# A change to a kernel

A Trainium2 kernel in raw Bass. Each change is traced through the code before it is run; then its result is given, and at the end why.

## The inputs

From the reference program:

~~~python
D_MODEL = 1024
BATCH = 1
SEQ = 1024
DEPTH = 1
HEAD_DIM = 64
Q_BLOCK = 128
EPS = 1e-6
A_HEADS = 8
A_W = A_HEADS * HEAD_DIM
B_HEADS = 8
B_W = B_HEADS * HEAD_DIM
B_Q_RANK = 256
B_KV_RANK = 128
IDX_HEADS = 8
IDX_DIM = 32
IDX_TOPK_MAX = 256
C_GROUPS = ((128, 1), (512, 4), (2048, 16))
C_HEADS_PER_GROUP = 4
C_HEADS = C_HEADS_PER_GROUP * len(C_GROUPS)
C_W = C_HEADS * HEAD_DIM
IN_WIDTHS = (A_W, A_W, A_W, A_HEADS, A_W,
             B_Q_RANK, B_KV_RANK, IDX_DIM, IDX_HEADS, B_W,
             C_W, C_W, C_W, C_W,
             D_MODEL, D_MODEL, D_MODEL)
D_IN = sum(IN_WIDTHS)
kernel_name = "hybrid_fox_dsa_dilated_gated"
F32 = jnp.float32
_drawn_inputs = setup_inputs
def setup_inputs(seed: int = 0) -> dict:
    key = jax.random.key(seed)
    ks = jax.random.split(key, 16)
    nrm = lambda k, shape, fan_in: jax.random.normal(k, shape, F32) * (fan_in ** -0.5)
    return {
        "x": jax.random.normal(ks[0], (BATCH, SEQ, D_MODEL), F32),
        "norm_g": 1.0 + 0.05 * jax.random.normal(ks[1], (DEPTH, D_MODEL), F32),
        "w_in": nrm(ks[2], (DEPTH, D_MODEL, D_IN), D_MODEL),
        "b_forget": 1.0 + 0.5 * jax.random.normal(ks[3], (DEPTH, A_HEADS), F32),
        "g_cq": 1.0 + 0.05 * jax.random.normal(ks[4], (DEPTH, B_Q_RANK), F32),
        "w_uq": nrm(ks[5], (DEPTH, B_Q_RANK, B_W), B_Q_RANK),
        "w_uq_idx": nrm(ks[6], (DEPTH, B_Q_RANK, IDX_HEADS * IDX_DIM), B_Q_RANK),
        "g_ckv": 1.0 + 0.05 * jax.random.normal(ks[7], (DEPTH, B_KV_RANK), F32),
        "w_ukv": nrm(ks[8], (DEPTH, B_KV_RANK, 2 * HEAD_DIM), B_KV_RANK),
        "w_a": nrm(ks[9], (DEPTH, A_W, D_MODEL), A_W),
        "w_b": nrm(ks[10], (DEPTH, B_W, D_MODEL), B_W),
        "w_c": nrm(ks[11], (DEPTH, C_W, D_MODEL), C_W),
        "w_o": nrm(ks[12], (DEPTH, D_MODEL, D_MODEL), D_MODEL),
        "final_g": 1.0 + 0.05 * jax.random.normal(ks[13], (D_MODEL,), F32),
    }
def setup_inputs(seed=0):
    import zlib
    import numpy as np
    out = dict(_drawn_inputs(seed))
    spreads = {}
    factors = {'g_ckv': 6.884}
    for name, (base, spread) in spreads.items():
        noise = np.random.default_rng([zlib.crc32(name.encode()), seed]).standard_normal(out[name].shape)
        drawn = base * np.exp(spread * noise) if base else spread * noise
        out[name] = __import__('jax').numpy.asarray(drawn.astype(out[name].dtype))
    for name, factor in factors.items():
        out[name] = (out[name] * factor).astype(out[name].dtype)
    return out
~~~

## The kernel

This version passes the check below. Parts that the changes do not touch are left out, as marked.

~~~python
from contextlib import ExitStack
import numpy as np
import concourse.bass as bass
from concourse import mybir
P = 128
D = 1024
T = 1024
KC = D // P
TB = T // P
HALF = 512
HD = 64
A_HEADS, B_HEADS, C_HEADS, IDX_HEADS = 8, 8, 12, 8
# ... lines 13 to 23 left out
COL, at = {}, 0
# ... lines 25 to 30 left out
ACTF = mybir.ActivationFunctionType
# ... lines 32 to 34 left out
RATE_B = 0.84
# ... lines 36 to 38 left out
SHARES = 3
PW = 432
NCH = {"a": 4, "b": 4, "c": 6}
def c_slope(h):
    return float(np.float32(2.0 ** (-8.0 * (h + 1) / C_HEADS)))
def build_plan():
    plan, uses, blocks = [], [0] * 4, []
    count = {"ring": 0, "tp": 0, "hs": 0, "S": 0, "L": 0, "unit": 0, "z": 0, "zt": 0, "qk": 0}
    tiles, unit_of_tp, units_seen, last_split = {}, [], [], {}
# ... lines 48 to 50 left out
    def ring():
        count["ring"] += 1
        return use(2 + count["ring"] % 2)
    def nxt(name, n=1):
        count[name] += n
        return count[name] - n
    def step(kind, **kw):
        plan.append((kind, kw))
        return kw
# ... lines 60 to 77 left out
    def tile_pieces(kind, c, src, chunks=KC, parts=1, **kw):
        u = [use(0), use(1)]
        tiles[kind, c] = u
# ... lines 81 to 95 left out
        for base in range(0, chunks, 4):
            nk = min(4, chunks - base)
            last = base + nk == chunks
# ... lines 99 to 116 left out
    def pump(pieces):
        waiting = len(soon)
        owed[0] += pieces
        while owed[0] >= 1 and fill:
            owed[0] -= 1
            flush_later()
            try:
                next(fill[0])
            except StopIteration:
                fill.pop(0)
                owed[0] += 1
                continue
            while waiting and soon:
                waiting -= 1
                soon.pop(0)()
        while waiting and soon:
            waiting -= 1
            soon.pop(0)()
        if not fill:
            owed[0] = 0.0
    def flush():
        while fill:
            pump(1)
        flush_later()
        flush_soon()
    picking = [("bit", n) for n in range(32)] + [("bound", 0), ("above", 0), ("above", 1), ("count", 0), ("equal", 0), ("equal", 1)]
    picking += [(kind, i) for i in range(2, TB) for kind in ("ties", "mask")]
    def pick():
# ... lines 145 to 188 stand in the diff
                step("q_split", ch=x["ch"], half=1)
            if s < n and x["br"] == "b" and x["ch"] + 1 < NCH["b"] and x["b"] == 6:
                step("q_split", ch=x["ch"] + 1, half=0)
            if x["br"] == "b" and s == 0:
                next(fill[0])
                owed[0] = 0.5
            elif x["br"] != "b" and s >= n:
                pump(1 if s == n else 0)
# ... lines 197 to 209 stand in the diff
                    flush()
                    fill.extend(qkv(br, ch + 1) if ch + 1 < NCH[br] else after())
            def v_turns(ch=ch):
# ... lines 213 to 219 stand in the diff
                for h in range(2 * ch, 2 * ch + 2) if ch else ():
# ... lines 221 to 228 stand in the diff
        for half in range(2):
            step("share_turn", br=br, half=half, use=ring())
    def merge(br):
        n = NCH[br]
        early = EARLY if br == "a" else 0
        for c in range(early, n):
            for piece, _ in enumerate(tile_pieces("z" + br, c, "h", br=br)):
# ... lines 236 to 255 left out
    def turn_back(half, parts, free=None):
# ... lines 257 to 294 left out
    for parts in ((0, 1), (2, 3)):
# ... lines 296 to 358 left out
    step("phase", name="a")
    attend("a", lambda: [tile_pieces("ea", c, "h") for c in range(EARLY)] + [merge("a")])
    step("phase", name="b")
# ... lines 362 to 368 stand in the diff
    fill.append(merge("b"))
    flush()
    step("phase", name="o")
    first_wo = len(blocks)
    for half in range(2):
        for cc in range(KC):
            blocks.append(dict(kind="wo", nk=4, c=cc, half=half))
# ... lines 376 to 387 left out
    plan = ordered
    return plan, blocks, dict(unit_of_tp=unit_of_tp, units=units_seen, tiles=tiles, first_wo=first_wo)
def hybrid_layer_kernel(nc, x, norm_g, w_in, b_forget, g_cq, w_uq, w_uq_idx, g_ckv, w_ukv, w_a, w_b, w_c, w_o, final_g,
                        out):
    plan, blocks, info = build_plan()
    tiles, units = info["tiles"], info["units"]
    with ExitStack() as ctx:
        def sb(name, shape, dt=F32, es=ctx):
# ... lines 396 to 401 left out
        def at(kib, name, shape, dt=F32):
            with ExitStack() as es:
                if kib:
                    sb(name + "_below", [P, int(kib * 256)], F32, es)
                return sb(name, shape, dt, es)
# ... lines 407 to 422 left out
        Y = {"c": at(0, "yc", [P, 6, T]), "a": at(0, "ya", [P, 4, T]), "b": at(64, "yb", [P, 4, T])}
# ... lines 424 to 426 left out
        def by_turns(tiles, channels):
            return [tiles[ch % len(tiles)] for ch in range(channels)]
        k_c = [hi_lo(k, f"kc{k}") for k in (16, 88, 80)]
        Q = {"c": by_turns([hi_lo(k, f"qc{k}") for k in (24, 36)], NCH["c"]),
             "a": by_turns([hi_lo(k, f"qa{k}") for k in (80, 16)], NCH["a"])}
        K = {"c": [k_c[0], k_c[1], k_c[0], k_c[1], k_c[2],
                   (at(64, "kc_high", [P, T], F32R)[:], at(72, "kc_low", [P, T], F32R)[:])],
             "a": by_turns([hi_lo(k, f"ka{k}") for k in (88, 56)], NCH["a"])}
# ... lines 435 to 441 stand in the diff
        bits, cand, keep, pos, val, thr, over, above, carry, need = (state[:, i, :] for i in range(10))
        pos, val, thr, over, need = (t.bitcast(F32) for t in (pos, val, thr, over, need))
        bmc = at(62, "bmc", [P, 2, 2 * P])
        negc = [at(k, f"negc{k}", [P, T]) for k in (64, 48, 52)]
        khb, qb, srow = at(80, "khb", [P, 2, T], F32R), at(88, "qb", [P, 2, 2, HALF], F32R), at(76, "srow", [P, T])
        statT, natS = at(24, "statT", [8, 3, T]), at(36, "natS", [P, TB, 3, 2, 4])
# ... lines 448 to 464 left out
        share_b = sb("share_b", [P, SHARES, HALF])
        ident = sb("ident", [P, P])
        tri_b = sb("tri_b", [P, P], BF16)
# ... lines 468 to 475 left out
        top8 = sb("top8", [P, 8])
        nmax = sb("nmax", [P, 8])
        ssq = sb("ssq", [P, TB])
# ... lines 479 to 484 stand in the diff
        banks8 = [slot[0][:, 0:HALF], slot[0][:, HALF:T], slot[1][:, 0:HALF], slot[1][:, HALF:T],
                  bank[2][:], bank[3][:], bank[0][:], bank[1][:]]
        qb_dram = nc.dram_tensor("qb_scratch", [B_HEADS // 2, P, T], F32, kind="Internal").ap()
        kb_dram = nc.dram_tensor("kb_scratch", [P, 2, T], F32R, kind="Internal").ap()
        vb_dram = nc.dram_tensor("vb_scratch", [P, TB, HD], F32, kind="Internal").ap()
        share_dram = {br: nc.dram_tensor(f"share_scratch_{br}", [C_HEADS, T], F32, kind="Internal").ap() for br in "cab"}
        cum_dram = nc.dram_tensor("cum_scratch", [A_HEADS, T], F32, kind="Internal").ap()
# ... lines 492 to 498 left out
        bank_full = [sem(f"bank_full{i}") for i in range(4)]
        bank_free = [sem(f"bank_free{i}") for i in range(4)]
        slot_full, slot_free, logit_ready = sem("slot_full"), sem("slot_free"), sem("logit_ready")
# ... lines 502 to 511 left out
        cum_stored, negc_in = sem("cum_stored"), [sem(f"negc_in{i}") for i in range(4)]
# ... lines 513 to 518 left out
        bias_ready = sem("bias_ready")
# ... lines 520 to 529 left out
        def full(eng, u):
            eng.wait_ge(bank_full[u[0]], u[1] + 1)
        def freed(eng, u):
            eng.wait_ge(bank_free[u[0]], u[1] + 1)
        def claim(pe, u):
            if u[1]:
                pe.wait_ge(bank_free[u[0]], u[1])
# ... lines 537 to 545 left out
        def block_done(eng, n):
            if blocks[n]["last"]:
                full(eng, blocks[n]["done"])
            else:
                eng.wait_ge(w_used, sum(not b["last"] for b in blocks[:n + 1]))
        loads, arrived = [], [0] * RAW
        for n, b in enumerate(blocks):
            rows = slice(b.get("base", 0) * P, (b.get("base", 0) + b["nk"]) * P)
            kind, c = b["kind"], b["c"]
            def cols(w, col, width=P):
# ... lines 556 to 584 left out
        def logit_bias(u, hh):
            if u["br"] == "a":
                return negc[(2 * u["ch"] + hh) % 4][:, 0:u["W"]]
            if u["br"] == "b":
                return score_of(u["b"])
            return bmc[:, hh, 0:P] if u["ch"] // 2 == 2 else bmc[:, hh, 2 * P - u["W"]:2 * P]
        def stats_of(u, hh):
            if u["br"] == "c":
                h4 = 2 * (u["ch"] % 2) + hh
                return stat[:, u["ch"] // 2, u["b"], 0, h4:h4 + 1], stat[:, u["ch"] // 2, u["b"], 1, h4:h4 + 1]
            k, h = (u["L"] + hh) % 8, 2 * u["ch"] + hh
# ... lines 596 to 603 stand in the diff
        for kind, a in plan:
            steps.setdefault(kind, []).append(a)
        last_low = {"w" + br: max(z["hs"] for z in steps["z_split"] if z["br"] == br) + 1 for br in "cab"}
        mix_base = {"a": 0, "b": 2 * KC}
        b_low = max(r["hs"] for r in steps["back"] if r["part"] < 3) + 1
        last_S, last_pv, last_logit = {}, {}, {}
        for u in units:
            last_S[u["br"], u["ch"]] = last_slot(u)
            last_pv[u["br"], u["ch"]] = u["pv"]
            last_logit[u["br"], u["ch"]] = u["L"] + 1
        last_share_c = [a["zn"] for a in steps["z_product"] if a["br"] == "c"][-1]
        first_share_a = next(a["k"] for a in steps["share"] if a["br"] == "a")
        units_c = [u for u in units if u["br"] == "c"]
        stat_uses = [a["use"] for a in steps["stat_turn"]]
        def turned_room(eng, grp):
            if grp["tp"] >= PTS:
                full(eng, info["unit_of_tp"][grp["tp"] - PTS]["pv"])
# ... lines 621 to 634 left out
        def _(sp):
# ... lines 636 to 641 left out
            for j in range(4):
                for at_col, name, width in ((0, "cq", 384), (384, "kidx", 40), (424, "fa", 8)):
                    w = w_in[0, 2 * j * P:(2 * j + 2) * P, COL[name]:COL[name] + width].rearrange("(k p) c -> p k c", p=P)
                    sp.dma_start(pw_raw[:, 2 * j:2 * j + 2, at_col:at_col + width], w).then_inc(nat_in[j], 16)
# ... lines 646 to 666 left out
        def _(pool):
            g = nc.gpsimd
            chain = [0]
            def then(ins):
                chain[0] += 1
                ins.then_inc(pool_consts, 1)
                pool.wait_ge(pool_consts, chain[0])
# ... lines 674 to 701 left out
            for kind, a in plan:
                if kind == "phase":
# ... lines 704 to 714 left out
                    if a["name"] == "c":
                        bias = b_forget[0].rearrange("(o h) -> o h", o=1).to_broadcast([P, A_HEADS])
# ... lines 717 to 813 left out
        def _(pe):
# ... lines 815 to 819 left out
            for kind, a in plan:
# ... lines 821 to 878 left out
                elif kind == "gate_sums":
                    pe.wait_ge(gates_ready, 1)
                    for half, u in enumerate(a["u"]):
# ... lines 882 to 884 left out
                        ins.then_inc(bank_full[u[0]], 1)
                elif kind == "b_k":
                    pe.wait_ge(pw_low, 3)
                    for th, u in enumerate(a["u"]):
                        claim(pe, u)
                        ts = slice(th * HALF, (th + 1) * HALF)
                        split_product(bank[u[0]][:], ukv_hl[:, 0, 0:2, :], ukv_hl[:, 1, 0:2, :], ckv_hl[:, 0, ts],
                                      ckv_hl[:, 1, ts], True, True).then_inc(bank_full[u[0]], 1)
                elif kind == "b_v":
# ... lines 894 to 899 left out
                    ins.then_inc(bank_full[u[0]], 1)
                elif kind in ("b_q", "i_q"):
# ... lines 902 to 906 left out
                    ts, cols = slice(th * HALF, (th + 1) * HALF), slice(a["c"] * P, (a["c"] + 1) * P)
# ... lines 908 to 910 left out
                    ins.then_inc(bank_full[u[0]], 1)
                elif kind == "i_dots":
# ... lines 913 to 915 left out
                    if a["S"] >= 2:
                        pe.wait_ge(slot_free, a["S"] - 1)
# ... lines 918 to 920 left out
                    for i in a["rows"]:
                        W = (i + 1) * P
                        for c0 in range(0, W, HALF):
                            c1 = min(W, c0 + HALF)
# ... lines 925 to 927 left out
                    ins.then_inc(slot_full, 1)
                elif kind == "v_turn":
# ... lines 930 to 936 left out
                    ins.then_inc(bank_full[a["use"][0]], 1)
                elif kind == "logits":
                    br, W = a["br"], a["W"]
                    if br != "b" and a["b"] == 0:
                        for w in "qk":
                            for u in tiles[w + br, a["ch"]]:
# ... lines 943 to 948 left out
                    if br == "b":
                        tq = slice(a["b"] % 4 * P, (a["b"] % 4 + 1) * P)
                        qt, kt, first = (qb[:, a["b"] // 4, 0, :], qb[:, a["b"] // 4, 1, :]), (khb[:, 0, :], khb[:, 1, :]), 0
# ... lines 952 to 981 stand in the diff
                        first = a["b"] // 2 * 2
# ... lines 983 to 994 stand in the diff
                        pe.wait_ge(slot_free, units_c[-1]["S"] + 1)
                    for j in range(4):
                        b = 4 * a["half"] + j
                        ins = pe.transpose(bank[a["use"][0]][0:8, j * P:(j + 1) * P],
                                           stat[:, a["g"], b].rearrange("p a h -> p (a h)"), ident[:])
                    ins.then_inc(bank_full[a["use"][0]], 1)
                elif kind == "stat_back":
# ... lines 1002 to 1008 left out
                    ins.then_inc(bank_full[a["use"][0]], 1)
                elif kind == "share_turn":
# ... lines 1011 to 1018 left out
                    ins.then_inc(bank_full[a["use"][0]], 1)
                elif kind == "final":
                    pe.wait_ge(slot_free, a["S"])
                    for half in range(2):
# ... lines 1023 to 1026 left out
                        for cc, tb in order:
# ... lines 1028 to 1030 left out
                            if half == 0 and cc == 0 and tb >= 4:
                                b = (2, 3, 0, 1)[tb - 4]
                                pe.wait_ge(bank_free[b], a["uses"][b])
# ... lines 1034 to 1044 left out
        def _(act):
# ... lines 1046 to 1048 left out
            def then(ins):
                chain[0] += 1
                ins.then_inc(act_chain, 1)
                act.wait_ge(act_chain, chain[0])
# ... lines 1053 to 1071 left out
            for kind, a in plan:
# ... lines 1073 to 1079 left out
                elif kind == "x_norm":
# ... lines 1081 to 1083 left out
                    first, last = a["blocks"]
# ... lines 1085 to 1137 left out
                elif kind == "gate_sums":
                    for half, u in enumerate(a["u"]):
                        full(act, u)
                        A(f_cum[:, half * HALF:(half + 1) * HALF], bank[u[0]][0:A_HEADS, :], ACTF.Copy,
                          scale=-1.0).then_inc(bank_free[u[0]], 1)
                elif kind == "b_k":
                    for th, u in enumerate(a["u"]):
                        full(act, u)
                        A(iq_hl[1][:, 0, th * HALF:(th + 1) * HALF], bank[u[0]][:], ACTF.Copy).then_inc(high_ready, 1)
                elif kind == "b_v":
                    u = a["u"][0]
                    full(act, u)
                    A(v_st[:].rearrange("p b d -> p (b d)"), bank[u[0]][:], ACTF.Copy).then_inc(bank_free[u[0]], 1)
                elif kind == "q_split":
                    ch, half = a["ch"], a["half"]
                    act.wait_ge(qb_in[half], 16 * (ch + 1))
                    A(qb[:, half, 0, :], qb[:, half, 1, :].bitcast(F32), ACTF.Copy).then_inc(q_high, 1)
                elif kind in ("b_q", "i_q"):
                    c, th, u = a["c"], a["th"], a["u"]
                    if kind == "b_q":
# ... lines 1158 to 1161 left out
                        dst, scale, done_sem = bq_raw[:], qs[:, c:c + 1], bank_free[u[0]]
                    else:
                        if c:
                            act.wait_ge(kv_spilled, 32)
                        dst, scale, done_sem = iq_hl[c][:, 0, :], 1.0, high_ready
                    full(act, u)
                    A(dst[:, th * HALF:(th + 1) * HALF], bank[u[0]][:], ACTF.Copy, scale=scale).then_inc(done_sem, 1)
                elif kind == "i_dots":
                    act.wait_ge(slot_full, a["S"] + 1)
                    if a["n"] >= RELUS:
                        act.wait_ge(relu_used, a["n"] - RELUS + 1)
                    W = sum((i + 1) * P for i in a["rows"])
                    A(relu_t[:, a["n"] % RELUS, 0:W], slot[a["S"] % 2][:, 0:W], ACTF.Relu).then_inc(slot_free, 1)
                elif kind in ("qc", "qa", "kc", "ka", "vc", "va"):
                    br, what, th = kind[1], kind[0], a["th"]
                    if what == "v" and a["c"] and th == 0:
                        full(act, tiles["V" + br, a["c"] - 1, 1])
                    elif kind == "vc" and th == 0:
                        act.wait_ge(kv_spilled, 32)
                    elif what != "v" and a["c"] >= 2 and th == 0:
                        act.wait_ge(slot_full, last_S[br, a["c"] - 2] + 1)
                    elif br == "a" and a["c"] == 0 and th == 0:
                        act.wait_ge(slot_full, last_S["c", NCH["c"] - (1 if what == "v" else 2)] + 1)
# ... lines 1185 to 1193 left out
                    if what == "v":
                        ins.then_inc(bank_free[th], 1)
                    else:
                        ins.then_inc(qk_high, 1)
                elif kind == "v_turn":
# ... lines 1199 to 1202 left out
                    A(V[br][a["ch"] % 2][:, 4 * a["half"]:4 * a["half"] + 4, :].rearrange("p b c -> p (b c)"), bank[a["use"][0]][:],
                      ACTF.Copy).then_inc(bank_free[a["use"][0]], 1)
                elif kind == "logits":
                    if a["br"] == "c" and a["b"] == 0:
                        g = a["ch"] // 2
                        if a["ch"]:
                            act.wait_ge(logit_ready, last_logit["c", a["ch"] - 1] + 1)
                        else:
                            act.wait_ge(pool_consts, 12)
                        m = band if g < 2 else pairs
                        for hh in range(2):
                            A(bmc[:, hh, 0:m.shape[1]], m, ACTF.Copy,
# ... lines 1215 to 1227 stand in the diff
                    for grp in u["groups"][a["groups"]]:
                        b = grp["use"][0]
                        n = len(grp["parts"])
                        full(act, grp["use"])
                        turned_room(act, grp)
                        A(PT[u["br"]][:, grp["tp"] % PTS, 0:n, :].rearrange("p c q -> p (c q)"), bank[b][:, 0:n * P],
                          ACTF.Copy).then_inc(bank_free[b], 1)
# ... lines 1235 to 1241 stand in the diff
                    elif br == "c" and ch // 2 == 1:
# ... lines 1243 to 1249 stand in the diff
                        W = P * (j + 3)
                        A(idle_out[:, 0:W], score_of(j + 2), ACTF.Sign, bias=cand[:, j:j + 1].bitcast(F32), scale=-1.0,
                          accum_out=val[:, j:j + 1]).then_inc(act_counted, 1)
                        counted += 1
                        act.wait_ge(act_counted, counted)
                elif kind == "stat_turn":
                    if a["half"] == 0:
                        full(act, a["use"])
                        y, src = stat_rows(a)
                        A(y, src, ACTF.Copy).then_inc(bank_free[a["use"][0]], 1)
                elif kind == "stat_back":
                    full(act, a["use"])
                    A(natS[:].rearrange("p i g a h -> p (i g a h)"), bank[a["use"][0]][:, 0:TB * 24],
                      ACTF.Copy).then_inc(bank_free[a["use"][0]], 1)
                    act.wait_ge(share_diff, 1)
                    A(eS[:], eS[:], ACTF.Exp).then_inc(share_exp, 1)
                elif kind == "share_turn":
                    full(act, a["use"])
                    n = C_HEADS if a["br"] == "c" else A_HEADS
                    A(share_rows[a["br"]][0:n, a["half"] * HALF:(a["half"] + 1) * HALF], bank[a["use"][0]][0:n, :],
                      ACTF.Copy).then_inc(share_rows_full, 1)
                    act.wait_ge(share_rows_full, 2 * "cab".index(a["br"]) + a["half"] + 1)
                    act.sem_inc(bank_free[a["use"][0]], 1)
                elif kind == "z":
                    br, c, th = a["br"], a["c"], a["th"]
                    full(act, a["u"][th])
                    if a["held"] is not None:
                        act.wait_ge(low_ready, a["held"] + 1)
                    A(tm[:, 2 * th, :], bank[th][:], ACTF.Tanh, scale=0.5).then_inc(z_tanh, 1)
                elif kind == "z_early":
# ... lines 1280 to 1284 left out
                    A(tm_early[:, th, :], bank[th][:], ACTF.Tanh, scale=0.5).then_inc(z_tanh, 1)
                elif kind == "z_split":
                    th = a["th"]
                    act.wait_ge(z_mul, a["zn"] + 1)
                    A(YH[a["br"]][:, a["c"], th * HALF:(th + 1) * HALF], tm[:, 2 * th + 1, :], ACTF.Copy).then_inc(high_ready, 1)
                elif kind == "g":
# ... lines 1291 to 1298 left out
                    A(gate_of(br, c, th), bank[th][:], ACTF.Tanh, scale=0.5).then_inc(bank_free[th], 1)
                elif kind == "m_split":
# ... lines 1301 to 1304 left out
                    A(hs[:, 0, cc, :], mT[:, cc, :], ACTF.Copy, scale=0.25).then_inc(m_high, 1)
                elif kind == "final":
                    for cc in range(KC):
                        if cc >= KC - 2:
                            A(hs[:, 0, cc, :], mT[:, cc, :], ACTF.Copy, scale=0.25).then_inc(m_high, 1)
# ... lines 1310 to 1312 left out
                    for b in range(TB):
                        act.wait_ge(o_free, b + 1)
                        A(junk_o[:, 0:HALF], xo[b][:, 0:HALF], ACTF.Square, accum_out=top8[:, b:b + 1]).then_inc(o_ssq_first, 1)
                        act.wait_ge(res_ready, b + 1)
                        A(junk_o[:, HALF:D], xo[b][:, HALF:D], ACTF.Square, accum_out=ssq[:, b:b + 1]).then_inc(o_ssq, 1)
# ... lines 1318 to 1322 left out
        def _(dve):
# ... lines 1324 to 1326 left out
            def then(ins):
                chain[0] += 1
                ins.then_inc(dve_chain, 1)
                dve.wait_ge(dve_chain, chain[0])
# ... lines 1331 to 1343 left out
            def next_bit(n):
                if n == 0:
                    dve.wait_ge(pool_causal, PICKS)
                    for j in range(PICKS):
                        W = P * (j + 3)
# ... lines 1349 to 1362 left out
            def count(j, op):
                W = P * (j + 3)
# ... lines 1365 to 1373 left out
            for kind, a in plan:
# ... lines 1375 to 1382 left out
                elif kind == "x_norm":
# ... lines 1384 to 1387 left out
                    first, last = a["blocks"]
# ... lines 1389 to 1439 left out
                elif kind == "x_turn":
# ... lines 1441 to 1447 left out
                    ins.then_inc(bank_free[b], 1)
# ... lines 1449 to 1455 left out
                elif kind == "gates":
                    dve.wait_ge(bias_in, 16)
                    v.tensor_tensor(f_sum[:], fnat, f_bias[:, 0:1, :].to_broadcast([P, TB, A_HEADS]), ALU.add).then_inc(
# ... lines 1459 to 1462 left out
                elif kind == "gate_sums":
                    for u in a["u"]:
                        freed(dve, u)
                    v.tensor_tensor_scan(f_cum[:], f_cum[:], f_cum[:], 0.0, ALU.add, ALU.max).then_inc(cum_ready, 1)
                elif kind in ("qc", "kc", "qa", "ka"):
# ... lines 1468 to 1474 left out
                    v.scalar_tensor_tensor(to, src, SCALE if kind[0] == "q" else 1.0, was.bitcast(F32),
                                           ALU.mult, ALU.subtract).then_inc(bank_free[th], 1)
                elif kind == "b_k":
# ... lines 1478 to 1481 left out
                    for th, u in enumerate(a["u"]):
                        dve.wait_ge(low_ready, a["hs"] + th + 1)
                        dve.sem_inc(bank_free[u[0]], 1)
# ... lines 1485 to 1489 left out
                elif kind == "i_q":
# ... lines 1491 to 1495 left out
                    dve.sem_inc(bank_free[u[0]], 1)
                elif kind == "i_dots":
                    dve.wait_ge(slot_free, a["S"] + 1)
# ... lines 1499 to 1501 left out
                    for i in a["rows"]:
                        W, w = (i + 1) * P, wnat[:, i, a["h"]:a["h"] + 1]
# ... lines 1504 to 1506 left out
                        else:
                            ins = v.scalar_tensor_tensor(score_of(i), part, w, score_of(i), ALU.mult, ALU.add)
                        to += W
                    ins.then_inc(relu_used, 1)
                    if a["h"] == IDX_HEADS - 1:
                        dve.wait_ge(relu_used, a["n"] + 1)
                        dve.sem_inc(score_done, len(a["rows"]))
                elif kind == "logits":
                    for hh in range(2):
                        slope = 2.0 ** (-(2 * a["ch"] + hh + 1)) if a["br"] == "b" else 1.0
                        s, o = slot_of(a, hh)
                        dve.wait_ge(slot_full, s + 1)
                        if a["br"] == "a" and a["b"] == 0:
                            dve.wait_ge(negc_in[(2 * a["ch"] + hh) % 4], 16 * (a["ch"] // 2 + 1))
                        if a["br"] == "c" and a["b"] == 0:
                            dve.wait_ge(bias_ready, 2 * a["ch"] + hh + 1)
                        if a["br"] == "a":
                            diagonal = o[:, a["W"] - P:a["W"]]
                            then(v.tensor_tensor(diagonal, diagonal, tri_b[:], ALU.add))
                        v.tensor_tensor_reduce(o, o, logit_bias(a, hh), -slope, 0.0, ALU.add, ALU.min,
                                               stats_of(a, hh)[0]).then_inc(logit_ready, 1)
                elif kind == "bit":
                    next_bit(a["n"])
                    dve.wait_ge(cand_ready, a["n"] + 1)
                    for j in range(PICKS):
                        if j not in BY_ACT:
                            then(count(j, ALU.is_lt))
                elif kind == "bound":
                    next_bit(32)
                    then(v.tensor_scalar(above, bits, 0xFFFF, None, ALU.bitwise_and))
                    then(v.tensor_scalar(above, above, 1.0, None, ALU.add))
# ... lines 1538 to 1560 left out
                elif kind == "ties":
                    i, j, W = a["n"], a["n"] - 2, P * (a["n"] + 1)
# ... lines 1563 to 1566 left out
                elif kind == "mask":
                    i, j, W = a["n"], a["n"] - 2, P * (a["n"] + 1)
# ... lines 1569 to 1573 left out
                elif kind == "stat_turn":
                    if a["half"] == 1:
                        full(dve, a["use"])
                        y, src = stat_rows(a)
                        v.tensor_copy(y, src).then_inc(bank_free[a["use"][0]], 1)
                elif kind == "stat_back":
                    freed(dve, a["use"])
                    nm = [natS[:, :, g, 0, :] for g in range(3)]
                    dn = [natS[:, :, g, 1, :] for g in range(3)]
# ... lines 1583 to 1682 left out
def kernel(**inputs):
# ... lines 1684 to 1689 left out
    for name in _INS:
        a = _np.ascontiguousarray(inputs[name])
        arrays[f"in_{name}_dram"] = a
        args.append(nc.dram_tensor(f"in_{name}_dram", a.shape, _mybir.dt.from_np(a.dtype), kind="ExternalInput").ap())
    for i, (shape, dtype) in enumerate(_OUTS):
        dt = _mybir.dt.from_np(_np.dtype(dtype))
        args.append(nc.dram_tensor(f"out_{i}_dram", shape, dt, kind="ExternalOutput").ap())
# ... lines 1697 to 1699 left out
~~~

## The check

Each version is built for the chip and then run in the instruction-level simulator with its race detector on. The run must end, and the outputs must be finite and agree with the reference within bounds. A version can fail by a data race, a semaphore race, a deadlock, NaN or inf, wrong values, a read of memory that it has not written, or a refusal by the build. The simulator fills memory that was never written with NaN and refuses most reads of bytes that still belong to an earlier tile.

## Change 1, to the kernel above

~~~diff
--- before.py
+++ after.py
@@ -145,44 +145,53 @@
         if picking:
             kind, n = picking.pop(0)
             step(kind, n=n)
-    def pair_run(units, before, rate):
-        n = len(units)
+    def pair_run(runs, before, rate):
+        n = len(runs)
         defer[0] = True
         for s in range(n + 2):
             for f in before.get(s, []):
                 f()
             def logits():
-                x = units[s]
-                x["slots"] = 2 if x["W"] > HALF else 1
-                x.update(S=nxt("S", x["slots"]), L=nxt("L", 2), unit=nxt("unit"))
-                units_seen.append(x)
-                plan.append(("logits", x))
-            def turn(x, groups):
-                for g in x["groups"][groups]:
+                run, wide = runs[s], sum(x["W"] for x in runs[s])
+                slots = 2 if wide > HALF else 1
+                first_S, col = nxt("S", slots), 0
+                for x in run:
+                    x.update(slots=slots, S=first_S, L=nxt("L", 2), unit=nxt("unit"), col=col, last=x is run[-1],
+                             held=runs[s - 1][0] if s else None)
+                    col += x["W"]
+                    units_seen.append(x)
+                    plan.append(("logits", x))
+            def turn(run, groups):
+                for g in run[0]["groups"][groups]:
                     g.update(use=ring(), tp=nxt("tp"))
-                    unit_of_tp.append(x)
-                step("turn", unit=x, groups=groups)
-            between = s < n and s >= 1 and units[s - 1]["W"] > HALF
+                    unit_of_tp.append(run[0])
+                step("turn", unit=run[0], groups=groups)
+            between = 1 <= s < n and runs[s - 1][0]["slots"] == 2
             if s < n and not between:
                 logits()
             if s >= 2:
-                units[s - 2]["pv"] = ring()
-                plan.append(("pv", units[s - 2]))
+                pv = ring()
+                for x in runs[s - 2]:
+                    x["pv"] = pv
+                    plan.append(("pv", x))
             if 1 <= s <= n:
-                x = units[s - 1]
-                parts = [(hh, c) for hh in range(2) for c in range(x["W"] // P)]
-                x["groups"] = [dict(parts=parts[g0:g0 + 4]) for g0 in range(0, len(parts), 4)]
+                parts = [(x["b"], hh, c) for x in runs[s - 1] for hh in range(2) for c in range(x["W"] // P)]
+                groups = [dict(parts=parts[g0:g0 + 4]) for g0 in range(0, len(parts), 4)]
+                for x in runs[s - 1]:
+                    x["groups"] = groups
                 if between:
-                    turn(x, slice(0, 2))
+                    turn(runs[s - 1], slice(0, 2))
                     logits()
-                    turn(x, slice(2, None))
+                    turn(runs[s - 1], slice(2, None))
                 else:
-                    turn(x, slice(0, None))
+                    turn(runs[s - 1], slice(0, None))
             if s < n:
-                plan.append(("exp", units[s]))
-                if units[s]["br"] == "c" and s % 2 == 1:
+                for x in runs[s]:
+                    plan.append(("exp", x))
+                if runs[s][0]["br"] == "c":
                     pick()
-            x = units[min(s, n - 1)]
+            x = runs[min(s, n - 1)][-1]
+            many = len(runs[min(s, n - 1)])
             if s < n and x["br"] == "a" and x["ch"] == NCH["a"] - 1 and x["b"] in (5, 6):
                 step("q_split", ch=0, half=x["b"] - 5)
             if s < n and x["br"] == "b" and x["ch"] and x["b"] == 2:
@@ -197,13 +206,13 @@
             elif x["br"] == "a" and x["ch"] == NCH["a"] - 1:
                 pump(1 if x["b"] >= 3 else 0)
             elif x["br"] == "c" and x["ch"] in (0, NCH["c"] - 1):
-                pump(1.25 if x["ch"] == 0 else 1.375)
+                pump(many * (1.25 if x["ch"] == 0 else 1.375))
             else:
-                pump(2 * rate)
+                pump(many * 2 * rate)
             flush_later()
         defer[0] = False
     def attend(br, after):
-        units, before = [], {}
+        runs, before = [], {}
         for ch in range(NCH[br]):
             def next_fill(ch=ch):
                 if br != "c" or ch:
@@ -213,7 +222,7 @@
                 for half in range(2):
                     tiles["V" + br, ch, half] = ring()
                     step("v_turn", br=br, ch=ch, half=half, use=tiles["V" + br, ch, half])
-            at = len(units)
+            at = len(runs)
             before.setdefault(at, []).append(next_fill)
             before.setdefault(at + 1, []).append(v_turns)
             if br == "a":
@@ -221,8 +230,12 @@
                     before.setdefault(at - 7 + 2 * (h % 2), []).append(lambda h=h: step("gate_row", h=h))
             for b in range(TB):
                 W = {0: P * min(b + 1, 2), 1: P * (b % 2 + 1), 2: P}[ch // 2] if br == "c" else P * (b + 1)
-                units.append(dict(br=br, ch=ch, b=b, W=W))
-        pair_run(units, before, 0.8)
+                x = dict(br=br, ch=ch, b=b, W=W)
+                if b % 2 and br == "c":
+                    runs[-1].append(x)
+                else:
+                    runs.append([x])
+        pair_run(runs, before, 0.8)
     def qkv(br, ch, parts=1):
         return [tile_pieces(w + br, ch, "h", parts=parts) for w in "qkv"]
     def share_turns(br):
@@ -362,7 +375,7 @@
     defer[0] = True
     next(fill[0])
     share_turns("a")
-    pair_run([dict(br="b", ch=ch, b=b, W=(b + 1) * P) for ch in range(NCH["b"]) for b in range(TB)], {}, RATE_B)
+    pair_run([[dict(br="b", ch=ch, b=b, W=(b + 1) * P)] for ch in range(NCH["b"]) for b in range(TB)], {}, RATE_B)
     share_turns("b")
     flush()
     step("phase", name="b_merge")
@@ -435,7 +448,7 @@
         V = {"c": [at(k, f"vc{k}", [P, TB, P]) for k in (32, 44)], "a": [at(k, f"va{k}", [P, TB, P]) for k in (68, 24)],
              "b": at(96, "vb", [P, TB, HD])}
         VT = {"c": at(48, "vtc", [P, T]), "a": at(72, "vta", [P, T])}
-        PR = {"c": at(52, "pc", [P, 2, 2 * P]), "a": at(28, "pa", [P, 2, T]), "b": at(32, "pb", [P, 2, T])}
+        PR = {"a": at(28, "pa", [P, 2, T]), "b": at(32, "pb", [P, 2, T])}
         PT = {"c": at(54, "ptc", [P, 4, 4, P]), "a": at(36, "pta", [P, 4, 4, P]), "b": at(40, "ptb", [P, 4, 4, P])}
         idle_out, ties = at(96, "idle_out", [P, T], BF16), at(96, "ties", [P, T], F16)
         idle_out8, state = at(71, "idle_out8", [P, 6 * P], U8), at(71.75, "state", [P, 10, PICKS], I32)
@@ -479,6 +492,7 @@
         rstd = sb("rstd", [P, 3, TB])
         qs = sb("qs", [P, B_HEADS // 2])
         negc.insert(1, negc_rows)
+        PR["c"] = share_b[:, 0:2, :]
         fg, junk_o, last_gate = score[:, 0:D], score[:, D:2 * D], score[:, 2 * D:3 * D]
         bank = [psum(f"bank{i}", HALF) for i in range(4)]
         slot = [psum(f"slot{i}", T) for i in range(2)]
@@ -596,8 +610,8 @@
             return nmax[:, k:k + 1], den[:, u["b"], h:h + 1]
         def slot_of(u, hh):
             if u["slots"] == 2:
-                return u["S"] + hh, slot[(u["S"] + hh) % 2][:, 0:u["W"]]
-            return u["S"], slot[u["S"] % 2][:, hh * HALF:hh * HALF + u["W"]]
+                return u["S"] + hh, slot[(u["S"] + hh) % 2][:, u["col"]:u["col"] + u["W"]]
+            return u["S"], slot[u["S"] % 2][:, hh * HALF + u["col"]:hh * HALF + u["col"] + u["W"]]
         def last_slot(u):
             return u["S"] + u["slots"] - 1
         steps = {}
@@ -952,30 +966,34 @@
                     else:
                         tq, qt, kt = slice(a["b"] * P, (a["b"] + 1) * P), Q[br][a["ch"]], K[br][a["ch"]]
                         first = first_key(a)
-                    for c0 in range(0, W, HALF):
-                        c1 = min(W, c0 + HALF)
+                    edges = [0] + [e - a["col"] for e in range(HALF, T, HALF) if a["col"] < e < a["col"] + W] + [W]
+                    for c0, c1 in zip(edges, edges[1:]):
                         for n, (qp, kp) in enumerate(((0, 0), (0, 1), (1, 0))):
                             for hh in range(2):
                                 rows = slice(HD * hh, HD * hh + HD)
                                 ins = pe.matmul(slot_of(a, hh)[1][:, c0:c1], qt[qp][rows, tq],
                                                 kt[kp][rows, first + c0:first + c1], start=n == 0, stop=n == 2)
-                                if n == 2 and c1 == W and (hh or a["slots"] == 2):
+                                if n == 2 and c1 == W and a["last"] and (hh or a["slots"] == 2):
                                     ins.then_inc(slot_full, 1)
                 elif kind == "turn":
                     u = a["unit"]
                     pe.wait_ge(slot_free, last_slot(u) + 1)
+                    col = {x["b"]: x["col"] for x in units if (x["br"], x["ch"]) == (u["br"], u["ch"])}
                     for grp in u["groups"][a["groups"]]:
                         claim(pe, grp["use"])
-                        for j, (row, c) in enumerate(grp["parts"]):
+                        for j, (b, row, c) in enumerate(grp["parts"]):
+                            at_col = col[b] + c * P
                             ins = pe.transpose(bank[grp["use"][0]][:, j * P:(j + 1) * P],
-                                               PR[u["br"]][:, row, c * P:(c + 1) * P], ident[:])
+                                               PR[u["br"]][:, row, at_col:at_col + P], ident[:])
                         ins.then_inc(bank_full[grp["use"][0]], 1)
                 elif kind == "pv":
-                    for grp in a["groups"]:
-                        freed(pe, grp["use"])
-                    if a["br"] != "b":
-                        freed(pe, tiles["V" + a["br"], a["ch"], 1])
-                    claim(pe, a["pv"])
+                    if a["col"] == 0:
+                        for grp in a["groups"]:
+                            freed(pe, grp["use"])
+                        if a["br"] != "b":
+                            freed(pe, tiles["V" + a["br"], a["ch"], 1])
+                        claim(pe, a["pv"])
+                    out = slice(a["b"] % 2 * P, a["b"] % 2 * P + P)
                     n = a["W"] // P
                     first = a["b"] + 1 - n
                     if a["br"] == "c" and a["ch"] // 2 == 1:
@@ -983,12 +1001,13 @@
                     at_part = {part: (grp["tp"] % PTS, j) for grp in a["groups"] for j, part in enumerate(grp["parts"])}
                     for c in range(n):
                         for hh in range(2):
-                            t, j = at_part[hh, c]
+                            t, j = at_part[a["b"], hh, c]
                             cols = slice(HD * hh, HD * hh + HD)
                             values = V["b"][:, c, :] if a["br"] == "b" else V[a["br"]][a["ch"] % 2][:, first + c, cols]
-                            ins = pe.matmul(bank[a["pv"][0]][cols, 0:P], values, PT[a["br"]][:, t, j, :],
+                            ins = pe.matmul(bank[a["pv"][0]][cols, out], values, PT[a["br"]][:, t, j, :],
                                             start=c == 0, stop=c == n - 1)
-                    ins.then_inc(bank_full[a["pv"][0]], 1)
+                    if a["last"]:
+                        ins.then_inc(bank_full[a["pv"][0]], 1)
                 elif kind == "stat_turn":
                     claim(pe, a["use"])
                     if a["g"] == 0 and a["half"] == 0:
@@ -1215,13 +1234,13 @@
                               scale=float(np.float32(c_slope(2 * a["ch"] + hh)) * np.float32(C_GROUPS[g][1]))
                               ).then_inc(bias_ready, 1)
                 elif kind == "exp":
-                    if a["unit"]:
-                        full(act, units[a["unit"] - 1]["groups"][-1]["use"])
+                    if a["held"] is not None:
+                        full(act, a["held"]["groups"][-1]["use"])
                     for hh in range(2):
                         act.wait_ge(logit_ready, a["L"] + hh + 1)
                         mx, dn = stats_of(a, hh)
-                        ins = A(PR[a["br"]][:, hh, 0:a["W"]], slot_of(a, hh)[1], ACTF.Exp, bias=mx, scale=-1.0, accum_out=dn)
-                        if hh or a["slots"] == 2:
+                        ins = A(PR[a["br"]][:, hh, a["col"]:a["col"] + a["W"]], slot_of(a, hh)[1], ACTF.Exp, bias=mx, scale=-1.0, accum_out=dn)
+                        if a["last"] and (hh or a["slots"] == 2):
                             ins.then_inc(slot_free, 1)
                 elif kind == "turn":
                     u = a["unit"]
@@ -1235,7 +1254,7 @@
                 elif kind == "pv":
                     br, ch, b = a["br"], a["ch"], a["b"]
                     full(act, a["pv"])
-                    y, src = Y[br][:, ch, :], bank[a["pv"][0]][:, 0:P]
+                    y, src = Y[br][:, ch, :], bank[a["pv"][0]][:, b % 2 * P:b % 2 * P + P]
                     if br == "c" and ch // 2 == 2:
                         y = y.rearrange("q (u c) -> q c u", c=16)[:, 2 * b:2 * b + 2, :]
                         src = src.rearrange("q (c u) -> q c u", c=2)
@@ -1243,7 +1262,9 @@
                         y = y.rearrange("q (x r) -> q r x", r=4)[:, b // 2, (b % 2) * P:(b % 2 + 1) * P]
                     else:
                         y = y[:, b * P:(b + 1) * P]
-                    A(y, src, ACTF.Copy).then_inc(bank_free[a["pv"][0]], 1)
+                    ins = A(y, src, ACTF.Copy)
+                    if a["last"]:
+                        ins.then_inc(bank_free[a["pv"][0]], 1)
                 elif kind == "bit":
                     act.wait_ge(cand_ready, a["n"] + 1)
                     for j in BY_ACT:
~~~

### Trace

1. Hunks in order.
 - `pair_run`: runs of units share `S`, `pv` and `groups`; adds `col`, `last`, `held`. `pick()` now runs once per c run.
 - `attend`: c blocks b and b+1 form one run; fill and `v_turns` are keyed by run.
 - b call: one-unit runs.
 - `PR["c"]`: moves from KiB 52 to `share_b[:, 0:2, :]`.
 - `slot_of`: adds `col`.
 - PE: logits edges, turn columns, pv output columns; `slot_full` and `bank_full` only on `last`.
 - ACT: exp columns, the `held` wait, `slot_free` and `bank_free` only on `last`; pv source columns.

2. Widths in c. Channels 0,1: 128+256 for b=0,1, then 256+256. Channels 2,3: 128+256. Channels 4,5: 128+128. The sum never exceeds 512, so `slots` is 1. Head hh occupies columns `hh * HALF + col` onward, with last end 512, so each head stays inside one 2 KiB bank. PR needs [P, 2, 512] and `share_b` is [P, 3, 512]: it fits.

3. Picks: formerly odd s of 48 units, 24 calls. Now 24 runs, 24 calls. The count is kept.

4. Logits edges. For a and b, `col` is 0: W=640 gives [0,512,640], W=512 gives [0,512], W=1024 gives [0,512,1024], as the old loop. For c, edges are [0,W]. The odd unit's `start` clears the bank's written-bits after the even unit's three products are complete. The Trainium skill's PSUM page says bits are cleared and not data, so the even columns survive.

5. Counts. A c run takes one S; the last hh=1 matmul of the odd unit gives one `slot_full`; the odd unit's hh=1 exp gives one `slot_free`. For a wide a unit, `slots` is 2, `last` is true and both heads increment. `logit_ready` gets two per unit and L moves by two per unit. All agree. The slot claim in the logits arm is left out; both units carry the same S.

6. Turn groups. 512 wide gives 8 parts, two groups; 384 gives 6 parts, groups of 4 and 2. In the 6-part case, b odd hh=0 c=1 sits at j=3 of the first group, and `at_part[a["b"], hh, c]` finds it. `at_col = col[b] + c * P` matches the column exp wrote. If PTS is 4, as the PT shape suggests, group tp reuses the place of run s-3 when run s-1 is turned; the pv of run s-3 was issued at s-1. No cycle there.

7. pv. Even unit writes columns 0:128, odd 128:256 of one bank; hh selects partitions 0:64 or 64:128, different quadrants. The second `start` comes after the first unit's last product. ACT waits `full(act, a["pv"])`, raised only by the last unit, so PE and ACT do not meet there. For a and b, odd blocks use 128:256 on both sides.

8. Does the ring deadlock? Apart from the V turns, a c step takes pv, a turn and at most one more turn: banks X, Y, X. The third use waits for the pv copy of run s-2; on ACT the pv entry precedes the turn entry. `exp` then waits for PE's transposes of run s-1, already issued. It closes.

9. Fill pace. `many * 1.6` is 3.2 pieces for a run, the same per channel. V turns stand at `at + 1` and pv of the channel's first run at `at + 2`. VT reuse waits on `tiles["V" + br, a["c"] - 1, 1]`; only about three pieces (q first, then k, then v) go before those turns. No inversion is visible; the piece count itself is left out.

10. `held` is None at the first run of a and b. Could PR["a"] or PR["b"] be overwritten under PE? That exp waits `logit_ready`, DVE waits `slot_full`, and PE raises it after the previous branch's turns and pv in plan order. PE matmuls complete in order, by the Trainium skill's TensorE page. It closes.

11. `share_b` as PR["c"]. The share values need c's statistics, turned after `pe.wait_ge(slot_free, units_c[-1]["S"] + 1)` and after the last c transposes on PE; their results pass through ACT and DVE to the DMA. The DMA lines are left out, but the semaphore waits along that data path order the write behind the PE reads. Every column transposed was written by exp first.

12. DVE against ACT inside a run. DVE's order for a run with S=s: even hh0 in bank A (columns 0:256), even hh1 in bank B, odd hh0 in bank A (256:512), odd hh1 in bank B. Its only gate for all four is `dve.wait_ge(slot_full, s + 1)`, plus bias waits at b=0. Each is `v.tensor_tensor_reduce(o, o, ...)`, a read and write of PSUM. ACT's exp for the even unit waits `logit_ready` L+1, then reads bank A columns 0:256; L+2, then reads bank B.

13. Does something hold DVE's odd hh0 until ACT's even hh0 read of bank A is over? `slot_free` is raised only by the odd unit's hh=1 exp, and the logits arm on DVE waits for no ACT signal here. The earlier code had one unit per slot: while ACT read bank A, DVE worked on bank B, and the next unit lay in the other slot behind `slot_free`. That protection does not cover the second unit of the same slot.

14. Could time separate them? DVE has `pick` work in front of its logits, so ACT may stand waiting at `logit_ready`. A 256-column DVE pass from PSUM is about (120+256)/0.96 = 392 ns. An ACT pass with a pointer bias is about 280+213 = 493 ns, before any cost for the accumulator. ACT starts even hh0 when DVE starts even hh1; 392 ns later DVE enters bank A with ACT still reading it. Next, ACT's even hh1 read meets DVE's odd hh1 in bank B. If ACT arrives late, behind its pv and turn copies, its even read can likewise start while DVE is in the odd pass.

15. Is this a fault when columns are disjoint? The PSUM page says any two of the three engines on one bank and quadrant collide whichever columns they touch, with wrong reads and dropped writes; it asks for semaphores by bank. Both operands here span all 128 partitions. By bytes alone, no pair overlaps: columns 0:256 and 256:512.

16. Weighing. Counts, columns, the ring and the `share_b` move all close. What stays open is the shared bank of a paired run: DVE's write for the odd unit and ACT's exp read of the even unit, ordered by nothing, in every c run. It depends on the detector judging by bank and not by bytes, so a pass remains quite possible. The forecast is a PSUM bank conflict between DVE and ACT in the first c runs.

Verdict before the run: it fails with a data race (chance of passing: 45 in 100).

### Result

The version failed with a data race.

~~~text
PsumBankConflict: PSUM bank conflict (core 0): Activation READ(slot0) and the earlier DVE WRITE(slot0) both use PSUM bank 4, partitions 0-31, and nothing orders them: the earlier instruction is DVE instruction #186 and engine Activation is only synchronized with DVE instructions through #183.
Prior Instruction I-13394 : DVE TENSOR_TENSOR_REDUCE_ADD_MIN wait:S[slot_full]>=41 out=[dt.float32@slot0_set+128:[[1024, 128], [1, 256]], dt.float32@c_tables_set+392:[[576, 128], [1, 1]]] in=[dt.float32@slot0_set+128:[[1024, 128], [1, 256]], dt.float32@bmc_set:[[512, 128], [1, 256]], 0, -1] isa_opcode=174 verify=True op_name=TENSOR_TENSOR_REDUCE_ADD_MIN rd1_en=True subdim=0 shape=CustomDveShape.TTSS imm2=0.0 row=1 perf_max=0 stateful=False 
Current Instruction I-10281 : ACT Activation wait:S[logit_ready]>=1 out=[dt.float32@share_b_set:[[1536, 128], [1, 128]], dt.float32@c_tables_set+388:[[576, 128], [1, 1]]] in=[dt.float32@slot0_set:[[1024, 128], [1, 128]], dt.float32@c_tables_set+384:[[576, 128], [1, 1]], -1, 0] func=ActivationFunctionType.Exp 
~~~

## Trying a fix

Steps 12 to 14 found this: ACT's `logit_ready` 1 covers DVE through #183, not odd-block #186 on `slot0` columns 128:384. A repair can delay each head's exp until the run's last unit finishes that head's bank; holding DVE would need a new signal.

~~~diff
--- before.py
+++ after.py
@@ -155,8 +155,8 @@
                 run, wide = runs[s], sum(x["W"] for x in runs[s])
                 slots = 2 if wide > HALF else 1
-                first_S, col = nxt("S", slots), 0
+                first_S, col, ready = nxt("S", slots), 0, count["L"] + 2 * len(run) - 2
                 for x in run:
                     x.update(slots=slots, S=first_S, L=nxt("L", 2), unit=nxt("unit"), col=col, last=x is run[-1],
-                             held=runs[s - 1][0] if s else None)
+                             held=runs[s - 1][0] if s else None, ready=ready)
                     col += x["W"]
                     units_seen.append(x)
@@ -1238,5 +1238,5 @@
                         full(act, a["held"]["groups"][-1]["use"])
                     for hh in range(2):
-                        act.wait_ge(logit_ready, a["L"] + hh + 1)
+                        act.wait_ge(logit_ready, a["ready"] + hh + 1)
                         mx, dn = stats_of(a, hh)
                         ins = A(PR[a["br"]][:, hh, a["col"]:a["col"] + a["W"]], slot_of(a, hh)[1], ACTF.Exp, bias=mx, scale=-1.0, accum_out=dn)
~~~

In the first c run `ready` is 2, so both units' head 0 exps wait for 3 and head 1 for 4, after DVE's last access to each bank. Single-unit runs keep their counts. DVE's paired logits precede both exps in the plan and need no exp of that run, so no cycle appears. The remaining risk is a later fault in the left-out fill pieces or the moved `share_b`. Chance of passing: 83 in 100.

The patched version passed the check.

The pass confirms that ordering each head's exp behind the run's last reduce in that bank is enough. It does not prove the `share_b` move or the fill order apart from the rest, and the patched version was not run on a chip. The patch cures the fault and keeps the packing. It gives up allowed overlaps in different banks, among them ACT's even head 0 exp with DVE's even head 1 pass, ACT's even head 1 exp with DVE's odd head 0 pass, and ACT's odd head 0 exp with DVE's odd head 1 pass.

## Why change 1 failed

Two engines on one PSUM bank and quadrant must be ordered, whatever columns they touch; the Trainium skill's PSUM page says so, and the checker holds to it. Before the change each slot held one unit, and its reuse went through `slot_free`, PE and `slot_full`.

On a chip, an overlap in time raises `PSUM_COLLISION`, with wrong reads by that page, so a chip would be harmed (not run).

The trace in hindsight. Right outcome by the right cause. Steps 12 and 13 decided it: one `slot_full` gate for four DVE passes, and no ACT signal before odd head 0. Step 14's late case, where ACT's even read comes with the odd pass already issued, is the order printed; but the first run has no pv or turn copy in front of its exp, so the reason that step gives for the lateness does not apply there. The result settles the doubt of steps 15 and 16: the checker judges by bank and refuses disjoint columns. The first run is 128 and 256 wide, so the columns of steps 12 and 15 and step 14's 392 ns and 493 ns fit only the runs of two 256-wide units. Step 5 left the slot claim unseen, step 6 assumed `PTS` is 4, step 9 the piece count, step 11 the DMA lines. The patched version keeps those parts as they are.

To carry over. When two units are packed into one PSUM bank, list each engine's passes over that bank in issue order, and check that a semaphore orders every two accesses by different engines to the same quadrant of it, reads included, whichever of the two goes first and whatever columns they touch.
